# A change to a kernel

A Trainium2 kernel in raw Bass. Each change is traced through the code before it is run; then its result is given, and at the end why.

## The inputs

From the reference program:

~~~python
D_MODEL = 1024
BATCH = 1
SEQ = 256
DEPTH = 2
GRID_W = 64
CTX_LEN = 256
EPS = 1e-6
MLA_HEADS = 8
Q_LORA = 256
KV_LORA = 128
QK_NOPE = 64
QK_ROPE = 32
V_HEAD = 64
QK_HEAD = QK_NOPE + QK_ROPE
ROPE_BASE = 10000.0
Q_BLOCK = 128
FNET_GROUPS = 4
FNET_GROUP_DIM = 64
FNET_C = FNET_GROUPS * FNET_GROUP_DIM
CONV_C = 256
CONV_W = 31
N_BRANCH = 3
PEER_HEADS = 8
N_KEYS = 128
N_EXPERTS = N_KEYS * N_KEYS
D_KEY = 128
PEER_TOPK = 16
PEER_CHUNK = 128
KV_IN = KV_LORA + QK_ROPE
REST_SPLITS = [Q_LORA, Q_LORA + FNET_C, Q_LORA + FNET_C + 2 * CONV_C]
IN_COLS = KV_IN + Q_LORA + FNET_C + 2 * CONV_C + N_BRANCH * D_MODEL
HEAD_DIM = 64
N_HEADS = D_MODEL // HEAD_DIM
SWA_Q_HEADS = N_HEADS // 2
SWA_KV_HEADS = max(1, SWA_Q_HEADS // 4)
MOBA_HEADS = N_HEADS - SWA_Q_HEADS
SWA_WIDTH = SWA_Q_HEADS * HEAD_DIM
SWA_KV_WIDTH = SWA_KV_HEADS * HEAD_DIM
MOBA_WIDTH = MOBA_HEADS * HEAD_DIM
MIX_WIDTH = SWA_WIDTH + MOBA_WIDTH
SWA_WINDOW = 128
SWA_BLOCK = 128
MOBA_BLOCK = 256
def setup_inputs(seed=0):
    out = dict(first_inputs(seed))
    for name, value in second_inputs(seed + 1).items():
        if name != "x":
            out[name + "_2"] = value
    return out
def setup_inputs(seed=0):
    import zlib
    import numpy as np
    out = dict(_drawn_inputs(seed))
    spreads = {}
    factors = {'ctx': 3.669,
     'g_norm1': 6.839,
     'g_ckv': 8.0,
     'g_cq': 8.0,
     'g_qn': 8.0,
     'g_kn': 8.0,
     'b_dw': 6.181,
     'g_cln': 8.0,
     'b_cln': 8.0,
     'g_norm2': 4.405,
     'ada_b_2': 8.919,
     'mix_b_in_2': 20.298,
     'attn_sinks_2': 18.407,
     'group_gain_2': 22.096,
     'norm_pre_2': 6.517,
     'norm_post_2': 7.055}
    for name, (base, spread) in spreads.items():
        noise = np.random.default_rng([zlib.crc32(name.encode()), seed]).standard_normal(out[name].shape)
        drawn = base * np.exp(spread * noise) if base else spread * noise
        out[name] = __import__('jax').numpy.asarray(drawn.astype(out[name].dtype))
    for name, factor in factors.items():
        out[name] = (out[name] * factor).astype(out[name].dtype)
    return out
~~~

## The kernel

This version passes the check below. Parts that the changes do not touch are left out, as marked.

~~~python
import math
from collections import deque
from contextlib import contextmanager
import concourse.bass as bass
import numpy as np
from concourse import mybir
F32 = mybir.dt.float32
U32 = mybir.dt.uint32
ALU = mybir.AluOpType
ACT = mybir.ActivationFunctionType
AX = mybir.AxisListType.X
P = 128
# ... lines 13 to 64 left out
class Program:
# ... lines 66 to 1360 left out
        self.G = sb("G", [P, NKEY // 2 // FIRSTS, S // TB, FIRSTS, TB])
# ... lines 1362 to 1367 left out
    def hybrid(self, l, weights, mods):
        nc, ps, a, ident, wring = self.nc, self.ps, self.a, self.ident, self.wring
        G, htok, dots, wgt = self.G, self.htok, self.dots, self.wgt
# ... lines 1371 to 1416 left out
        L_AT, L_STEP, SUMS_AT, H_AT, TAIL_AT = 10, 2, 42, 43, 51
# ... lines 1418 to 1439 left out
        with self.phase("loaded", "keyed", "w1", "full", "copied", "sfull", "first", "rest", "stored0", "stored1", "affd", "rooted", "scaled", "normed",
# ... lines 1441 to 1657 left out
            def _(act):
# ... lines 1659 to 1752 left out
                for e in range(NE):
# ... lines 1754 to 1756 left out
                    if e == TAIL_AT:
# ... lines 1758 to 1760 left out
            def _(dve):
# ... lines 1762 to 1789 left out
                def route_x(e):
# ... lines 1791 to 1802 left out
                    if e == TAIL_AT:
                        self.route_shift(dve, shifted, 1)
                    if TAIL_AT < e <= TAIL_AT + 3:
                        self.route_pick(dve, routed, e - TAIL_AT - 1)
                    if e == TAIL_AT + 4:
# ... lines 1808 to 1842 left out
                    if j == 0:
                        dve.wait_ge(gelud.sem, q + 1)
                        c = n % COLS
                        v.tensor_tensor(wgt[:, s, :], wgt[:, s, :], gate[:, n // COLS, c:c + LAG], ALU.mult).then_inc(weighed.sem, 1)
                        dve.wait_ge(weighed.sem, q + 1)
                    if n == COLS:
                        dve.wait_ge(turned2.sem, 1)
                    if n % COLS == 0:
                        ins = v.tensor_scalar(acc, v_row, wgt[:, s, j:j + 1], None, ALU.mult)
                    else:
                        ins = v.scalar_tensor_tensor(acc, v_row, wgt[:, s, j:j + 1], acc, ALU.mult, ALU.add)
                    ins.then_inc(summed.sem, 1)
                    dve.wait_ge(summed.sem, n + 1)
                def steps(first, last):
                    for n in range(first, last):
                        dot(n)
                        if n >= LAG:
                            add(n - LAG)
                        if n == COLS + 4:
                            residual(0)
                def residual(t):
                    dve.wait_ge(turned2.sem, t + 1)
                    for k in range(KD):
                        x = xT[:, k, t * P:(t + 1) * P]
                        done(dve, v.scalar_tensor_tensor(x, ps[:, 6 + k // 4, (k % 4) * P:(k % 4 + 1) * P],
                                                         mod[:, 5 * KD + k, 0:1], x, ALU.mult, ALU.add), added)
                self.norm_dve(dve, 0, affd, rooted, scaled)
                dve.wait_ge(scaled.sem, KD)
                v.tensor_scalar(minus, ids[:, 2, :], -1.0, None, ALU.mult).then_inc(minused.sem, 1)
                for b in range(NB):
                    make(b)
                    route_in_build(b)
                for e in range(NE):
                    weigh_all(e)
                    route_x(e)
                    steps(steps_at(e), steps_at(e + 1))
                    if e == NE - SPARE:
                        for n in range(ALL - LAG, ALL):
                            add(n)
                residual(1)
    def gate_row(self):
        return self.hT[:, 0:4, 0:S]
    def carried(self, t, b=None):
        first, n = (4 * t, 4) if b is None else (4 * t + 2 * b, 2)
        return self.hT[:, first:first + n, S:2 * S]
    def ffn_up_slot(self, s, q):
        return self.wring[:, s, q * 2048:(q + 1) * 2048].rearrange("p (k n) -> p k n", k=KD)
    def ffn_down_slot(self, s):
        return self.wring[:, s, 4096:6144].rearrange("p (k n) -> p k n", k=2)
    def memory_gather(self):
        sb = self.sb
        self.sc = sb("sc", [P, 16, NKEY])
        self.own_pairs = sb("pairs", [P, OWN, 2 * D])
        self.htok = sb("htok", [P, 2, D])
        self.acc = sb("acc", [P, 2, D])
        self.junk = sb("junk", [P, D])
        self.dots = sb("dots", [P, 3, GRP])
        self.wgt = sb("wgt", [P, 3, GRP])
        self.diag = sb("diag", [P, 3, GRP - min(BYDVE), P])
        self.qp = sb("qp", [P, 2, S])
    def query_and_keys(self, l, weights):
        def start(sp, landed):
            sp.dma_start(self.wring[:, 0, 0:KD * 512].rearrange("p (k n) -> p k n", k=KD), weights(0)).then_inc(landed.sem, 16)
            sp.dma_start(self.xT[:, :, S:2 * S], self.a["keys"][l]).then_inc(landed.sem, 16)
            sp.dma_start(self.iot[:], self.a["iota16"]).then_inc(landed.sem, 16)
            return 3
        return start
    def experts(self, l, weights):
        tiles = 2
        nc, ps, a, ident = self.nc, self.ps, self.a, self.ident
        htok, acc, junk, dots, wgt, diag = self.htok, self.acc, self.junk, self.dots, self.wgt, self.diag
        xT, hT, mod, eid, gate = self.xT, self.hT, self.mod, self.eid, self.gate
        table = a["uv_second"]
        NG = COLS // GRP
        ALL = tiles * NG
        def by_dve(G):
            return BYDVE[G // NG]
        def dve_before(G):
            return sum(by_dve(g) for g in range(G))
        def pe_before(G):
# ... lines 1923 to 1930 stand in the diff
        qp, keys, sc, later = self.qp, self.xT[:, :, S:2 * S], self.sc, self.hT[:, :, S:2 * S]
        def slot(s):
            return self.wring[:, s, 0:KD * 512].rearrange("p (k n) -> p k n", k=KD)
        def pair(r):
            if r < OWN:
                return self.own_pairs[:, r, :]
            return self.wring[:, (r - OWN) // 2, (r - OWN) % 2 * 2 * D:((r - OWN) % 2 + 1) * 2 * D]
        def at_of(G, j):
            return (G % 3) * GRP + j
        def u_of(G, j):
            return pair(at_of(G, j))[:, 0:D]
        def v_of(G, j):
            return pair(at_of(G, j))[:, D:2 * D]
        spread_bias = self.wring[0:34, 0, 4096:4096 + 16 * P].rearrange("b (h p) -> b h p", h=16)
        distances = self.wring[0:34, 1, 4096:4096 + 512]
        bias_of_bucket = self.wring[0:32, 1, 4608:4608 + 16]
        bias_row = self.sc[:].rearrange("p (s a) n -> p s (a n)", s=4)
        row_at = {ROWS_FROM + h // 2: (h - h % 2, h - h % 2 + 1) for h in range(16)}
        gate_row = self.gate_row()
        def gate_diag(k):
            return hT[:, 4 + k // 2, k % 2 * P:(k % 2 + 1) * P]
        def mixed_banks(t):
            return 2 * (t % 2)
        def quiet(G):
            return next(((a, b) for a, b in QUIET if a == G), None)
        def inside(G):
            return any(a < G < b for a, b in QUIET)
        names = [f"pair{i}" for i in range(PAIRS)]
        self.weights_in = [Signal(nc.alloc_semaphore(n)) for n in ("wgu0", "wgu1", "wd0", "wd1")]
        with self.phase("turned", "hready", "dotted", "gelud", "weighed", "summed", "diagd", "mixed", "gdiag", "gfull", "gput", "xturned",
                        "xput", "added", "colsd", "shifted", "exped", "routed", "listed",
                        "w1", "full", "copied", "sfull", "first", "rest",
                        "tabled", "spread", "rowfull", "rowed", "st0", "st1", "st2", "st3", "affd", "rooted", "scaled", "normed", *names) as (
                block, turned, hready, dotted, gelud, weighed, summed, diagd, mixed, gdiag, gfull, gput, xturned,
                xput, added, colsd, shifted, exped, routed, listed,
                w1, full, copied, sfull, first, rest,
                tabled, spread, rowfull, rowed, st0, st1, st2, st3, affd, rooted, scaled, normed, *landed):
            stored = (st0, st1, st2, st3)
            @block.tensor
            def _(pe):
                def turn_h(t):
                    if t >= 1:
                        pe.wait_ge(hready.sem, 2 * t)
                    for k in range(KD):
                        m = nc.tensor.transpose(ps[:, 6 + k // 4, (k % 4) * P:(k % 4 + 1) * P], hT[:, k, t * P:(t + 1) * P], ident[:])
                    m.then_inc(turned.sem, 1)
                def spread_gate():
                    pe.wait_ge(gdiag.sem, KD)
                    pe.wait_ge(hready.sem, 2 * tiles)
                    for k in range(KD):
                        m = nc.tensor.matmul(ps[:, 6 + k // 4, (k % 4) * P:(k % 4 + 1) * P], self.ones[:], gate_diag(k), start=True, stop=True)
                    m.then_inc(gfull.sem, 1)
                def turn_x(t):
                    pe.wait_ge(gput.sem, 2)
                    if t:
                        pe.wait_ge(xput.sem, 2)
                    for k in range(KD):
                        m = nc.tensor.transpose(ps[:, 6 + k // 4, (k % 4) * P:(k % 4 + 1) * P], xT[:, k, t * P:(t + 1) * P], ident[:])
                    m.then_inc(xturned.sem, 1)
                def row(h):
                    if h >= 2:
                        pe.wait_ge(rowed.sem, h - 1)
                    nc.tensor.matmul(ps[:, 4 + h % 2, :], spread_bias[:, h, :], distances, start=True,
                                     stop=True).then_inc(rowfull.sem, 1)
                def score(h):
                    pe.wait_ge(copied.sem, h + 1)
                    if h >= 2:
                        pe.wait_ge(rest.sem, h - 1)
                    for t in range(2):
                        m = nc.tensor.matmul(ps[:, 4 + h % 2, t * 256:(t + 1) * 256], qp[:, h % 2, t * P:(t + 1) * P], keys[:, h, :],
                                             start=True, stop=True)
                    m.then_inc(sfull.sem, 1)
                def mix(G, before):
                    t, n, d = G // NG, G % NG, by_dve(G)
                    for i in range(GRP - d):
                        pe.wait_ge(diagd.sem, before + (i + 1))
                        for b in range(2):
                            m = nc.tensor.matmul(ps[:, mixed_banks(t) + b, :], diag[:, G % 3, i, :], v_of(G, d + i)[:, b * 512:(b + 1) * 512],
                                                 start=n == 0 and i == 0, stop=n == NG - 1 and i == GRP - d - 1)
                        m.then_inc(mixed.sem, 1)
# ... lines 2011 to 2029 left out
                for G in range(ALL):
                    if quiet(G):
                        q0, q1 = quiet(G)
                        each = GRP - by_dve(G)
                        with pe.Fori(0, (q1 - q0) // 3) as i:
                            for x in range(3):
                                mix(q0 + x, i * (3 * each) + pe_before(q0 + x))
                    elif not inside(G):
                        mix(G, pe_before(G))
                    if G == GATE_ROW:
                        spread_gate()
                    if G in X_TURNS:
                        turn_x(X_TURNS.index(G))
                    if G in row_at:
                        if row_at[G][0] == 0:
                            pe.wait_ge(tabled.sem, 48)
                            pe.wait_ge(spread.sem, 1)
                        for h in row_at[G]:
                            row(h)
            @block.gpsimd
            def _(pool):
                for G in range(ALL):
                    t, n = G // NG, G % NG
                    if G in PART_OF_GROUP:
                        pool.wait_ge(listed.sem, PART_OF_GROUP[G])
                    if G == OWN // GRP:
                        pool.wait_ge(full.sem, H1)
                    for j in range(GRP):
                        if G >= 3:
                            d = by_dve(G - 3)
                            if j < d:
                                pool.wait_ge(summed.sem, dve_before(G - 3) + j + 1)
                            else:
                                pool.wait_ge(mixed.sem, pe_before(G - 3) + j - d + 1)
                        nc.gpsimd.indirect_dma_start(pair(at_of(G, j)), None, table, bass.IndirectOffsetOnAxis(
                            ap=eid[:, t, n * GRP + j:n * GRP + j + 1], axis=0)).then_inc(landed[at_of(G, j)].sem, 16)
            @block.scalar
            def _(act):
                def copy_h(t):
                    act.wait_ge(turned.sem, t + 1)
                    for b in range(2):
                        nc.scalar.activation(htok[:, t % 2, b * 512:(b + 1) * 512], ps[:, 6 + b, :], ACT.Copy).then_inc(hready.sem, 1)
                def copy_row(h):
                    act.wait_ge(rowfull.sem, h + 1)
                    if h >= 4:
                        act.wait_ge(stored[h % 4].sem, 16 * (h // 4))
                    nc.scalar.activation(bias_row[:, h % 4, :], ps[:, 4 + h % 2, :], ACT.Copy).then_inc(rowed.sem, 1)
                def out(h):
                    act.wait_ge(sfull.sem, h + 1)
                    nc.scalar.activation(sc[:, 2 * h:2 * h + 2, :].rearrange("p a n -> p (a n)"), ps[:, 4 + h % 2, 0:256],
                                         ACT.Copy).then_inc(first.sem, 1)
                    nc.scalar.activation(later[:, h, :], ps[:, 4 + h % 2, 256:512], ACT.Copy).then_inc(rest.sem, 1)
                def exp_part(i):
                    act.wait_ge(shifted.sem, i + 1)
                    self.route_exp_now(act, exped, *PARTS[i])
                def bend(G, dots_before):
                    act.wait_ge(dotted.sem, dots_before + GRP)
                    nc.scalar.activation(wgt[:, G % 3, :], dots[:, G % 3, :], ACT.Gelu_apprx_tanh).then_inc(gelud.sem, 1)
                def spread_out(G, groups_before, freed):
                    d = by_dve(G)
                    act.wait_ge(weighed.sem, groups_before + 1)
                    for i in range(GRP - d):
                        if freed is not None:
                            act.wait_ge(mixed.sem, freed + (min(i + 1, GRP - by_dve(G - 3))))
                        nc.scalar.activation(diag[:, G % 3, i, :], ident[:], ACT.Copy,
                                             scale=wgt[:, G % 3, d + i:d + i + 1]).then_inc(diagd.sem, 1)
                def diagonal_gate():
                    for k in range(KD):
                        nc.scalar.activation(gate_diag(k), ident[:], ACT.Copy, scale=mod[:, 5 * KD + k, 0:1]).then_inc(gdiag.sem, 1)
                def copy_gate():
                    act.wait_ge(gfull.sem, 1)
                    for b in range(2):
                        nc.scalar.activation(gate_row[:, 2 * b:2 * b + 2, :], ps[:, 6 + b, :].rearrange("p (k n) -> p k n", k=2),
                                             ACT.Copy).then_inc(gput.sem, 1)
                def copy_x(t):
                    act.wait_ge(xturned.sem, t + 1)
                    act.wait_ge(listed.sem, len(PARTS))
                    for b in range(2):
                        nc.scalar.activation(self.carried(t, b), ps[:, 6 + b, :].rearrange("p (k n) -> p k n", k=2),
                                             ACT.Copy).then_inc(xput.sem, 1)
                self.norm_act(act, 0, rooted, scaled, normed)
                for h in range(H1):
                    act.wait_ge(full.sem, h + 1)
                    if h >= 2:
                        act.wait_ge(sfull.sem, h - 1)
                    nc.scalar.activation(qp[:, h % 2, :], ps[:, h % 4, 0:S], ACT.Copy).then_inc(copied.sem, 1)
                    if h == 0:
                        out(0)
                    elif h > 1:
# ... lines 2119 to 2127 stand in the diff
                        q0, q1 = quiet(G)
                        each = GRP - by_dve(G)
                        with act.Fori(0, (q1 - q0) // 3) as i:
                            for x in range(3):
                                bend(q0 + x, i * (3 * GRP) + GRP * (q0 + x))
# ... lines 2133 to 2142 stand in the diff
                        copy_gate()
                    if G - 1 in X_TURNS:
                        copy_x(X_TURNS.index(G - 1))
                    for h in row_at.get(G, ()):
                        copy_row(h)
                self.load_root(act)
            @block.sync
            def _(sp):
                sp.dma_start(slot(1), weights(1)).then_inc(w1.sem, 16)
                for G in range(ALL):
                    if G in row_at:
                        if row_at[G][0] == 0:
                            sp.wait_ge(listed.sem, len(PARTS))
                            sp.dma_start(self.cols[:], a["cols_second"][0]).then_inc(colsd.sem, 16)
                            sp.dma_start(bias_of_bucket, a["rel_bias"]).then_inc(tabled.sem, 16)
                            sp.dma_start(distances, a["distance_rows"]).then_inc(tabled.sem, 16)
                            sp.dma_start(self.wring[32:34, 0, 4096:4096 + 16 * P], a["mask_of_head"]).then_inc(tabled.sem, 16)
                        for h in row_at[G]:
                            sp.wait_ge(rowed.sem, h + 1)
                            sp.dma_start(self.scratch[h, 0:P * 512].rearrange("(p j) -> p j", j=512),
                                         bias_row[:, h % 4, :]).then_inc(stored[h % 4].sem, 16)
                for k in range(4):
                    sp.wait_ge(stored[k].sem, 64)
                sp.wait_ge(colsd.sem, 16)
                sp.wait_ge(summed.sem, dve_before(ALL - 1))
                sp.wait_ge(mixed.sem, pe_before(ALL - 1))
                for s in range(2):
                    for q, name in enumerate(("ffn_w_gate", "ffn_w_up")):
                        sp.dma_start(self.ffn_up_slot(s, q), a[name][0, 0, :, s * FCH:(s + 1) * FCH].rearrange(
                            "(k p) n -> p k n", p=P)).then_inc(self.weights_in[s].sem, 16)
                for s in range(2):
                    sp.dma_start(self.ffn_down_slot(s), a["ffn_w_down"][0, 0, s * FCH:(s + 1) * FCH, :].rearrange(
                        "(k p) n -> p k n", p=P)).then_inc(self.weights_in[2 + s].sem, 16)
            @block.vector
            def _(dve):
                v = nc.vector
                def dot(G):
                    t, n = G // NG, G % NG
                    if n == 0:
                        dve.wait_ge(hready.sem, 2 * (t + 1))
                    for j in range(GRP):
                        dve.wait_ge(landed[at_of(G, j)].sem, 16 * (G // 3 + 1))
                        v.tensor_tensor_reduce(out=junk[:], in0=u_of(G, j), in1=htok[:, t % 2, :], scale=1.0, scalar=0.0,
                                               op0=ALU.mult, op1=ALU.add, accum_out=dots[:, G % 3, j:j + 1]).then_inc(dotted.sem, 1)
                        dve.wait_ge(dotted.sem, GRP * G + j + 1)
                def weigh(G):
                    t, n, s = G // NG, G % NG, G % 3
                    dve.wait_ge(gelud.sem, G + 1)
                    v.tensor_tensor(wgt[:, s, :], wgt[:, s, :], gate[:, t, n * GRP:(n + 1) * GRP], ALU.mult).then_inc(weighed.sem, 1)
                    dve.wait_ge(weighed.sem, G + 1)
                def add_up(G):
                    t, n = G // NG, G % NG
                    o = acc[:, t % 2, :]
                    for j in range(by_dve(G)):
                        w = wgt[:, G % 3, j:j + 1]
                        if n == 0 and j == 0:
                            ins = v.tensor_scalar(o, v_of(G, j), w, None, ALU.mult)
                        else:
                            ins = v.scalar_tensor_tensor(o, v_of(G, j), w, o, ALU.mult, ALU.add)
                        ins.then_inc(summed.sem, 1)
                        dve.wait_ge(summed.sem, dve_before(G) + j + 1)
                def scale_add(t, src):
                    for b in range(2):
                        done(dve, v.tensor_tensor(acc[:, t, b * 512:(b + 1) * 512].rearrange("p (k n) -> p k n", k=2),
                                                  src(b).rearrange("p (k n) -> p k n", k=2), gate_row[:, 2 * b:2 * b + 2, :], ALU.mult), added)
                    x = self.carried(t)
                    done(dve, v.tensor_tensor(x, x, acc[:, t, :].rearrange("p (k n) -> p k n", k=4), ALU.add), added)
                def join_first():
                    dve.wait_ge(mixed.sem, pe_before(NG))
                    dve.wait_ge(gput.sem, 2)
                    dve.wait_ge(xput.sem, 4)
                    scale_add(0, lambda b: ps[:, mixed_banks(0) + b, :])
                def head_lists(h):
                    dve.wait_ge(first.sem, h + 1)
                    for g in (2 * h, 2 * h + 1):
                        self.route_list(dve, routed, g)
                    self.route_sums(dve, routed, slice(h, h + 1))
                    self.route_head(dve, routed, h)
                def pick_part(i):
                    t, heads = PARTS[i]
                    self.route_shift(dve, shifted, t, heads)
                    for part in range(3):
                        self.route_pick(dve, routed, part, heads)
                    self.route_ids(dve, routed, 0, t, heads, listed)
                def gate_part(i):
                    t, heads = PARTS[i]
                    self.route_gate(dve, routed, exped, t, i + 1, heads)
                def route_ahead(G):
                    if G in HEAD_AT:
                        head_lists(HEAD_AT[G])
                    elif LIST_FROM <= G < LIST_FROM + 8:
                        if G == LIST_FROM:
                            dve.wait_ge(rest.sem, H1)
                        for g in (2 * (G - LIST_FROM), 2 * (G - LIST_FROM) + 1):
                            self.route_list(dve, routed, g, later[:, g // 2, g % 2 * NKEY:(g % 2 + 1) * NKEY])
                    elif HEADS_FROM <= G < HEADS_FROM + 4:
                        if G == HEADS_FROM:
                            self.route_sums(dve, routed, slice(0, H1))
                        for h in (2 * (G - HEADS_FROM), 2 * (G - HEADS_FROM) + 1):
                            self.route_head(dve, routed, h)
                    for i, when in TAIL_AT.items():
                        if when == G:
                            pick_part(i)
                            gate_part(i)
                self.norm_dve(dve, 0, affd, rooted, scaled)
                for h in range(2):
                    head_lists(h)
                    pick_part(h)
                for G in range(ALL):
                    if row_at.get(G, (1,))[0] == 0:
                        dve.wait_ge(tabled.sem, 48)
                        done(dve, v.tensor_copy(spread_bias[0:32], bias_of_bucket.unsqueeze(2).to_broadcast([32, 16, P])), spread)
                    dot(G)
                    if G == JOIN_FIRST:
                        join_first()
# ... lines 2258 to 2266 stand in the diff
        T = 2 * S if both else S
        hT = self.hT
        mods = self.modulation_weights(a["w_mod"][0])
        base = len(self.held)
        self.memory_route()
        mixer = len(self.held)
        self.memory_mixer()
        load = self.merge_unit(l)[1]
        self.mixer(l, T, mods if l == 0 else None)
        def w_of(name):
            return lambda j: a[name][l, :, bass.ds(j * 512, 512)].rearrange("(k p) n -> p k n", p=P)
        ada = self.modulation_weights(a["ada_w"][l], 1)
        later = (ada, 1 + l, EARLY // KD, 2)
        if both:
            self.merge(l, S, S, self.first_unit(w_of("w_out")), later)
            self.residual_out(w_of("w_out"), S, self.first_unit(w_of("w_query")))
            self.memory_scores_first()
            self.scores_first(l, 2, w_of("w_query"), False, ahead=lambda sp, landed: load(sp, 0, 0, landed))
            self.merge_routing(l, w_of("w_out"), self.first_unit(w_of("w_query")))
            self.release(mixer)
            self.memory_hybrid()
            self.hybrid(l, w_of("w_query"), self.modulation_weights(a["w_mod"][1]))
        else:
            self.merge(l, 0, S, self.first_unit(w_of("w_out")), later)
            self.residual_out(w_of("w_out"), 0, self.query_and_keys(l, w_of("w_query")))
            self.release(mixer)
            self.memory_gather()
            self.experts(l, w_of("w_query"))
        self.release(base)
    def memory_second(self):
        sb = self.sb
        self.bias = [sb("bias", [P, 16, P]), sb("bias", [P, 16, S])]
        self.rows = sb("rows", [P, VW + HA])
        self.hff = sb("hff", [P, 2, 2, S])
        self.sgf = sb("sgf", [P, 2, 2, S])
        self.cols_of = [self.cols, sb("cols_second", [P, B_N])]
        self.x2 = sb("x2", [P, 2, D])
        self.yc = sb("yc", [P, 2, D])
        self.coef = sb("coef", [P, D])
        self.gaterows = sb("gaterows", [P, 2, D])
        self.junk2 = sb("junk2", [P, 2, 512])
        self.stat = sb("stat", [P, 7, 16])
        self.eps = sb("eps", [P, 1])
        self.affs = sb("affs", [P, 6, KD])
        self.shifts = sb("shifts", [P, 6, KD])
        self.att = sb("att", [P, 2, 5, 16])
        self.lsum = sb("lsum", [P, (72 - EARLY) * P])
        self.room = sb("room", [P, 6144])
    def second_block(self):
        nc, ps, a, ones, ident, cond = self.nc, self.ps, self.a, self.ones, self.ident, self.cond
        xT, hT, out, modraw = self.xT, self.hT, self.out, self.modraw
        rows, hff, sgf, cols_of, x2, yc, coef, gaterows = (
            self.rows, self.hff, self.sgf, self.cols_of, self.x2, self.yc, self.coef, self.gaterows)
        junk, stat, eps, affs, shifts, att, lsum = self.junk2, self.stat, self.eps, self.affs, self.shifts, self.att, self.lsum
        NCH, PARTS = DFF // FCH, (72 - EARLY) * P // LATE_W
        NP = 8
        wflat = self.wring[:].rearrange("p s n -> p (s n)")
        xflat = xT[:].rearrange("p k t -> p (k t)")
        room = self.room
        qt = xflat[:, 0:NP * S].rearrange("p (j t) -> p j t", j=NP)
        pr = xflat[:, 2048:3072].rearrange("p (s n) -> p s n", s=2)
        pt = xflat[:, 3072:4096].rearrange("p (s n) -> p s n", s=2)
        lslot = room[:].rearrange("p (q k n) -> p q k n", q=2, k=KD)
        kbd = room[:, 0:2560].rearrange("p (j n) -> p j n", j=5)
        vt = room[:, 2560:3840].rearrange("p (t n) -> p t n", t=2)
        ytok = room[:, 3840:4864]
        sc = room[:, 4864:5888].rearrange("p (s n) -> p s n", s=2)
        wo = wflat[:, 4096:4096 + KD * D].rearrange("p (k n) -> p k n", k=KD)
        W = (512, 512, 512, 128, VW)
        at = [sum(W[:i]) for i in range(5)]
        tiles = [(u, n) for u in range(4) for n in range(W[u] // P)]
        last_of = [4, 8, 12, 13, 17]
        FLIP = (0, 0, 1, 0)
        KORDER = (0, 4, 1, 5, 2, 6, 3, 7)
        HALVES = (0.5, 1.0, 0.5)
        GATE_AT = (0, 16, 40)
        SCALE = HD ** -0.5
        def bank(t, c):
            return ps[:, 2 * t + c, :]
        def entering(E, t, c):
# ... lines 2347 to 3109 left out
def _layout(i):
    f = np.float32
    i = {k: np.asarray(v, dtype=f) for k, v in i.items()}
# ... lines 3113 to 3151 left out
    return {k: np.ascontiguousarray(v) for k, v in d.items()}
def _build(nc, arrays, program=Program):
    a = {n: nc.dram_tensor(f"in_{n}", v.shape, mybir.dt.from_np(v.dtype), kind="ExternalInput").ap() for n, v in arrays.items()}
# ... lines 3155 to 3161 left out
def kernel(**inputs):
# ... lines 3163 to 3167 left out
    r = run_bass_kernel_spmd(nc, [{f"in_{n}": v for n, v in arrays.items()}], core_ids=[0])
    return np.ascontiguousarray(r.results[0]["out_0"])[None]
~~~

## The check

Each version is built for the chip and then run in the instruction-level simulator with its race detector on. The run must end, and the outputs must be finite and agree with the reference within bounds. A version can fail by a data race, a semaphore race, a deadlock, NaN or inf, wrong values, a read of memory that it has not written, or a refusal by the build. The simulator fills memory that was never written with NaN and refuses most reads of bytes that still belong to an earlier tile.

## Change 1, to the kernel above

~~~diff
--- before.py
+++ after.py
@@ -1923,8 +1923,9 @@
             return GRP * G - dve_before(G)
         PARTS = [(0, slice(0, 1)), (0, slice(1, 2)), (0, slice(2, 4)), (0, slice(4, 8)), (1, slice(0, 8))]
         PART_OF_GROUP = {0: 1, 4: 2, 8: 3, 16: 4, 32: 5}
-        HEAD_AT = {0: 2, 1: 3, 3: 4, 5: 5, 7: 6, 9: 7}
-        TAIL_AT = {2: 2, 3: 11, 4: 26}
+        HEAD_AT = {1: 2, 3: 3, 5: 4, 7: 5, 8: 6, 10: 7}
+        TAIL_AT = {2: 4, 3: 11, 4: 26}
+        EXP_BEHIND = {3: 0, 5: 1}
         ROWS_FROM, GATE_ROW, X_TURNS, JOIN_FIRST = 34, 28, (30, 32), 34
         LIST_FROM, HEADS_FROM = 12, 20
         QUIET = ((13, 25), (42, 63))
@@ -2119,9 +2120,9 @@
                         out(h - 1)
                     if h == 3:
                         copy_h(0)
+                    if h - 1 in EXP_BEHIND:
+                        exp_part(EXP_BEHIND[h - 1])
                 out(H1 - 1)
-                exp_part(0)
-                exp_part(1)
                 copy_h(1)
                 for G in range(ALL):
                     if quiet(G):
@@ -2133,10 +2134,12 @@
                                 spread_out(q0 + x, i * 3 + (q0 + x), i * (3 * each) + pe_before(q0 + x - 3))
                     elif not inside(G):
                         bend(G, GRP * G)
-                        for i, when in TAIL_AT.items():
-                            if when == G:
+                        if G == TAIL_AT[4]:
+                            exp_part(4)
+                        spread_out(G, G, pe_before(G - 3) if G >= 3 else None)
+                        for i in (2, 3):
+                            if G == TAIL_AT[i]:
                                 exp_part(i)
-                        spread_out(G, G, pe_before(G - 3) if G >= 3 else None)
                     if G == GATE_ROW - 1:
                         diagonal_gate()
                     if G == GATE_ROW + 1:
@@ -2258,9 +2261,12 @@
                     if G == 0:
                         gate_part(0)
                         gate_part(1)
-                    route_ahead(G)
+                    if G >= LIST_FROM:
+                        route_ahead(G)
                     weigh(G)
                     add_up(G)
+                    if G < LIST_FROM:
+                        route_ahead(G)
                 scale_add(tiles - 1, lambda b: acc[:, tiles - 1, b * 512:(b + 1) * 512])
     def first_layer(self, l, both):
         nc, a = self.nc, self.a
~~~

### Trace

1. The hunks in order.
- Constants: `HEAD_AT` moves heads 2..7 from G 0,1,3,5,7,9 to 1,3,5,7,8,10. `TAIL_AT[2]` goes from 2 to 4. `EXP_BEHIND = {3: 0, 5: 1}` is new.
- Scalar engine, first loop: `exp_part(0)` and `exp_part(1)` move from behind `out(H1 - 1)` into the `h` loop. They touch `shifted` and `exped`.
- Scalar engine, group loop: part 4 keeps its place between `bend` and `spread_out`. Parts 2 and 3 go behind `spread_out`. Touched: `wgt`, `diag`, `weighed`, `mixed`, `diagd`.
- Vector engine: `route_ahead(G)` runs after `add_up(G)` for G < 12, and before `weigh(G)` otherwise.
- No tile, shape or semaphore is added.

2. Sizes. `PART_OF_GROUP` puts tile 1's part at group 32. Part 0, one head with 16 picks, serves groups 0..3, so GRP is 4, NG is 32 and ALL is 64. H1 is 8, matching the eight `LIST_FROM` trips. Parts cover groups 0-3, 4-7, 8-15, 16-31 and 32-63.

3. `EXP_BEHIND`: `h - 1 in EXP_BEHIND` parses as `(h - 1) in ...`, giving h=4 for part 0 and h=6 for part 1. Can ACT hang at h=4? It waits `shifted >= 1`. The Vector engine reaches `route_shift` of part 0 after `norm_dve` and `head_lists(0)`, which waits `first >= 1`. `out(0)` ran at h=0. At h=6 the wait is `shifted >= 2`, behind `head_lists(1)`, which needs `first >= 2`. `out(1)` ran at h=2. Nothing printed in `pick_part(0)`, `head_lists(1)` or `pick_part(1)` waits on an ACT instruction later than these, and `gate_part(0)` comes only at G=0. The wait is one-directional.

4. While ACT stands at h=4, does the tensor engine block something the Vector engine needs? `score(h)` waits `copied >= h+1` and `rest >= h-1`. A stalled ACT may stall later scores and `full`, but heads 0 and 1 are already in `sc`. Pool waits `full >= H1` only at `G == OWN // GRP`, and the Vector prologue does not wait on `landed`. Lines 2011 to 2029 of the tensor block are left out, but they cannot alter what the Vector prologue needs. No cycle is seen.

5. Does running exp earlier remove an ordering? Previously part 0 relied on `act.wait_ge(shifted.sem, i + 1)` for its data; the intervening `sfull` waits are about tensor work, not about the Vector engine's route output. The same wait is inside `exp_part`. ACT neighbours are now `out(3)`, which writes `sc[:, 6:8]` and `later[:, 3]`, and the h=5 copy into `qp[:, 1]`. Which bytes `route_exp_now` touches is in left-out lines; the arguments `*PARTS[i]` select the same slices as before. `exped` rises in order 0,1,2,3,4, and `route_gate` gets `i + 1`, so the counts still name their parts.

6. Are head lists ready before each tail? Head 2 is listed at G=1 and head 3 at G=3; part 2, heads 2..3, is picked at G=4. Heads 4,5,6,7 come at G=5,7,8,10; part 3 is picked at G=11. `first` reaches 8 by `out(7)`, before ACT's group loop. Each of heads 2..7 appears exactly once, and no tail precedes its head.

7. Tile 0's lists against tile 1's. Could route lists be overwritten before part 3 finishes? G=11 is below `LIST_FROM`, so `route_ahead(11)` runs after `add_up(11)` and ends with `gate_part(3)`, which takes `exped` target 4. `route_list` from `later` starts at G=12, behind `dot(12)` on the same queue. The exp of part 3 is therefore finished before tile 1's lists begin. The switch of position between G=11 and G=12 neither skips nor doubles a call: the conditions `>=` and `<` are complementary.

8. G=4 by hand. Vector: `dot(4)` brings `dotted` to 20; `weigh(4)` waits `gelud >= 5` and raises `weighed` to 5; `add_up(4)`; `pick_part(2)` raises `shifted` to 3; `gate_part(2)` takes `exped` target 3. ACT: `bend(4)` waits 20; `spread_out(4)` waits `weighed >= 5` and `mixed` counts of group 1; then `exp_part(2)` waits `shifted >= 3`. The order weigh then shift on one side matches spread then exp on the other. Had exp stayed in front of `spread_out` it would still resolve, since neither `weigh` nor `add_up` needs `diagd`.

9. Does `spread_out(4)` obtain its `mixed` count? Tensor `mix(1)` waits `diagd` from `spread_out(1)`, already issued by ACT. The matmuls read pairs whose landing the Vector engine observed before `weighed`. G=11 repeats this with group 8. Tensor waits for gate rows and rows start at G=28 and beyond, so they cannot block group 8.

10. G=26. Vector: `dot(26)`, `route_ahead(26)` with `shifted` 5 and `exped` 5, then `weigh(26)`. ACT: `bend(26)`, `exp_part(4)` under `if G == TAIL_AT[4]`, then `spread_out(26)` waiting `weighed >= 27`. Putting exp behind the spread would have hung here, as weigh waits behind the gate; the separate branch avoids that. `inside(26)` is false, and 4 and 11 are also outside (13,25) and (42,63), so none of the three calls is skipped.

11. Pool supply. At G=8 it waits `listed >= 3`. The Vector engine gives that at the end of G=4, having needed only groups 0..4. At G=16 it waits 4, given at G=11; at G=32 it waits 5, given at G=26. Pool groups 5..7 depend on mixes of groups 2..4, independent of the new list position. No gather waits for a list that lies behind that gather's own dot.

12. Gate data before `weigh`. At G=0, `head_lists(2)` no longer stands between `gate_part(1)` and `weigh(0)`. Could `weigh(0)` read `gate` without a semaphore, the hazard the Trainium skill's VectorE page describes for a same-engine read-after-write? `weigh(0)` reads `gate[:, 0, 0:4]`, written by `gate_part(0)`. `gate_part(1)` and its `routed` dependencies follow that write, though the body of `route_gate` is not printed. Part 1's gate is read at G=4, after the lists of G=1 and G=3. Part 2's gate is written at G=4 and read at G=8; part 3's at 11 and read at 16. Part 4 keeps its placement.

13. Slots of `wgt`, `dots` and `diag`. `bend(G)` overwrites `wgt[G%3]` after `dotted` of group G, which the Vector engine raises after `add_up(G-3)`. In `spread_out` the waits on `mixed` still guard `diag`. `dot(G)` reuses `dots[G%3]` after `weigh(G-3)` saw `gelud`. The quiet ranges begin at 13, after the last moved call, so the `Fori` bases `GRP * (q0 + x)` and `pe_before` stay true.

14. Neighbours of the moved `route_ahead`: `add_up` ends in `dve.wait_ge(summed.sem, ...)`, and the next `dot` writes `junk` and `dots`. An overlap with unseen route scratch would lie on the Vector queue, with `done` waits where printed.

15. Weighing. Every moved wait has an earlier, independent producer, the producer and consumer orders agree at G=4, 11 and 26, and lists precede picks. The riskiest new access is part 0's exp amid the score copies; `act.wait_ge(shifted.sem, i + 1)` closes its input, and `gate_part`'s `exped` target covers its output. The remaining doubt is hidden scratch in the route helpers. The forecast is a pass.

Verdict before the run: it passes the check (chance of passing: 88 in 100).

### Result

The version passed the check. It also gave the right result on a Trainium2 chip.

## Why change 1 passed

A near version deadlocked:

~~~text
DeadlockException: Deadlock detected!
simulate(): machine quiescent with 43 timeline(s) still parked — deadlock:
  core 0 I-16209: parked on SemWait { wait: SyncWait { sync_type: semaphore, id: 110, ant_name: Some("p10_diagd"), wait_mode: sem_ge_imm, wait_value: Some(105), wait_reg: None }, receive_overhead_ns: 29 }
  core 0 I-16907: parked on SemWait { wait: SyncWait { sync_type: semaphore, id: 111, ant_name: Some("p10_mixed"), wait_mode: sem_ge_imm, wait_value: Some(105), wait_reg: None }, receive_overhead_ns: 8 }
[cut]
~~~

From that version to this one:

~~~diff
--- before.py
+++ after.py
@@ -2135,7 +2135,9 @@
                     elif not inside(G):
                         bend(G, GRP * G)
+                        if G == TAIL_AT[4]:
+                            exp_part(4)
                         spread_out(G, G, pe_before(G - 3) if G >= 3 else None)
-                        for i, when in TAIL_AT.items():
-                            if when == G:
+                        for i in (2, 3):
+                            if G == TAIL_AT[i]:
                                 exp_part(i)
                     if G == GATE_ROW - 1:
~~~

Group 26 is the tight place. `G >= LIST_FROM` holds there, so the Vector engine runs `route_ahead(26)` before `weigh(26)`, and `gate_part(4)` in it needs the fifth `exped`. On the scalar engine `spread_out(26)` first waits `weighed` for 27, which only `weigh(26)` gives. `if G == TAIL_AT[4]:` puts `exp_part(4)` before `spread_out`, so the exponentials run and both queues go on.

The near version put every exp of the group loop behind `spread_out`. At 26 the scalar engine waits for `weighed` 27 and the Vector engine for `exped` 5: a cycle. The message shows the likely victims. With GRP 4 and no Vector share in tile 0, `pe_before(26)` is 104. The tensor engine's first wait in `mix(26)` is then `diagd` 105, and the gather of group 29 waits `mixed` 105. The two waits of the cycle are in the cut part.

Parts 2 and 3, at 4 and 11, follow the opposite order: below `LIST_FROM` the Vector engine weighs first, then routes. Their exp may stand behind `spread_out`, since `weigh` needs only `gelud`. The rule comes from the code's in-order queues and waits; the deadlock message agrees.

The trace in hindsight. The forecast was right. Step 10 decided it: it named the hang that exp behind the spread causes at 26, and the near run confirms it. Step 14 is false for the moved calls: "`add_up` ends in `dve.wait_ge(summed.sem, ...)`". For G below 12 the loop is `range(by_dve(G))`; the parked 105 equals 4*26 + 1, which gives a Vector share of 0 in tile 0, so `add_up` issues nothing there. What precedes the moved routing is the `weighed` wait in `weigh`. Steps 4, 5, 12 and 14 rested in part on left-out tensor lines and route helpers; the pass settles those doubts for the simulator, and the chip's right result supports it there.

To carry over. When work that another engine waits for is moved across a wait on that same engine, write both queues' orders for each group separately, above all where a condition such as `G >= LIST_FROM` reverses one side's order for some groups only.
